# A change to a kernel

A Trainium2 kernel in raw Bass. Each change is traced through the code before it is run; then its result is given, and at the end why.

## The inputs

From the reference program:

~~~python
D_MODEL = 1024
BATCH = 1
SEQ = 512
DEPTH = 1
N_HEADS = 16
HEAD_DIM = 64
N_KV_GROUPS = 4
HEADS_PER_GROUP = N_HEADS // N_KV_GROUPS
CMP_BLOCK = 32
CMP_STRIDE = 16
CMP_HIDDEN = 256
SEL_BLOCK = 64
N_SELECT = 16
WINDOW = 512
NSA_Q_BLOCK = 64
FORCE = 1e4
CONV_DIM = D_MODEL
CONV_WIDTH = 3
N_MEM = 256
MEM_HEADS = 4
MEM_HEAD_DIM = D_MODEL // MEM_HEADS
REL_BUCKETS = 32
REL_MAX_DIST = 128
D_FF = 2816
EPS = 1e-6
NEG = -1e30
NSA_WIDTH = N_HEADS * HEAD_DIM
KV_WIDTH = N_KV_GROUPS * HEAD_DIM
MEM_WIDTH = MEM_HEADS * MEM_HEAD_DIM
IN_SPLITS = (NSA_WIDTH, 6 * KV_WIDTH, 3 * N_HEADS, 3 * CONV_DIM, MEM_WIDTH, 3 * D_MODEL)
IN_WIDTH = NSA_WIDTH + 6 * KV_WIDTH + 3 * N_HEADS + 3 * CONV_DIM + MEM_WIDTH + 3 * D_MODEL
CHUNK = 64
SWA_HEADS = 16
SWA_KV_HEADS = 2
SWA_HEAD_DIM = 64
SWA_GROUP = SWA_HEADS // SWA_KV_HEADS
SWA_WINDOW = 128
SWA_WIN_CHUNKS = SWA_WINDOW // CHUNK
SWA_BLOCK = 128
GLA_HEADS = 4
GLA_KEY_DIM = D_MODEL // 2
GLA_VAL_DIM = D_MODEL
def setup_inputs(seed=0):
    out = dict(first_inputs(seed))
    for name, value in second_inputs(seed + 1).items():
        if name != "x":
            out[name + "_2"] = value
    return out
def setup_inputs(seed=0):
    import zlib
    import numpy as np
    out = dict(_drawn_inputs(seed))
    spreads = {}
    factors = {'q_norm_g': 8.0,
     'k_norm_g': 8.0,
     'cmp_pe_k': 8.0,
     'cmp_pe_v': 4.072,
     'conv_b': 5.011,
     'mem_norm_g': 8.0,
     'mem_q_norm_g': 8.0,
     'mem_k_norm_g': 8.0,
     'ffn2_norm_g': 2.673,
     'norm_mix_w_2': 4.821,
     'b_gate_2': 8.0,
     'attn_sinks_2': 8.0,
     'gla_gate_b_2': 4.805,
     'gla_norm_w_2': 8.0,
     'norm_mem_q_w_2': 8.0,
     'norm_mem_kv_w_2': 8.0,
     'norm_ffn_w_2': 15.332,
     'norm_final_w_2': 8.06}
    for name, (base, spread) in spreads.items():
        noise = np.random.default_rng([zlib.crc32(name.encode()), seed]).standard_normal(out[name].shape)
        drawn = base * np.exp(spread * noise) if base else spread * noise
        out[name] = __import__('jax').numpy.asarray(drawn.astype(out[name].dtype))
    for name, factor in factors.items():
        out[name] = (out[name] * factor).astype(out[name].dtype)
    return out
~~~

## The kernel

This version passes the check below. Parts that the changes do not touch are left out, as marked.

~~~python
from contextlib import ExitStack
from itertools import chain
import numpy as np
import concourse.bass as bass
from concourse import mybir
F32 = mybir.dt.float32
F32R = mybir.dt.float32r
ALU = mybir.AluOpType
ACT = mybir.ActivationFunctionType
AX = mybir.AxisListType
P = 128
S = 512
D = 1024
FF = 2816
HF = FF // 2
KD = D // P
# ... lines 17 to 49 left out
    c[:, :P] = (t[:, None] > t[None, :]) & (t[:, None] // 64 == t[None, :] // 64)
    c[:64, P] = 1.0
    c[64:, P + 1] = 1.0
    return c
VECS = {}
_n = 0
for _name, _k in (("g1", 8), ("gmix", 8), ("g2", 8), ("gmem", 8), ("cw", 24), ("cb", 8), ("gq", 1), ("gk", 1),
                  ("gmq", 2), ("gmk", 2), ("gmix2", 8), ("bg2", 16), ("ggla", 2), ("gmemq2", 8),
                  ("gmemkv2", 8), ("gf2", 8), ("gfin", 8), ("pek", 16), ("pev", 16), ("sink", 16)):
    VECS[_name] = (_n, _k)
    _n += _k
# ... lines 61 to 66 stand in the diff
    def __init__(self, handle):
        self.handle, self.value, self.reached = handle, 0, {}
    def tick(self, *items, by=1):
        self.value += by
        for item in items:
            self.reached[item] = self.value
        return self.handle, by
    def at(self, item):
        return self.handle, self.reached.get(item, 0)
class Once:
    def __init__(self, eng):
        self.eng, self.met = eng, {}
    def wait_ge(self, handle, value):
        if value > self.met.get(handle.name, 0):
            self.met[handle.name] = value
            self.eng.wait_ge(handle, value)
class Count:
    def then_inc(self, handle, by):
        return self
    def wait_ge(self, handle, value):
        return self
# ... lines 88 to 91 left out
class Banks:
    def __init__(self, aps):
        self.aps, self.of, self.owner, self.turn, self.held = aps, {}, [None] * 8, {}, set()
        self.rings = {}
    def begin(self):
        self.owner, self.turn, self.held = [None] * 8, {}, set()
    def use(self, role, item, hold=False):
        ring = self.rings[role]
        n = self.turn.get(ring, 0)
        while ring[n % len(ring)] in self.held:
            n += 1
        self.turn[ring] = n + 1
        b = ring[n % len(ring)]
        before, self.owner[b] = self.owner[b], item
# ... lines 106 to 117 left out
        self.kind, self.number, self.tiles = kind, number, tiles
# ... lines 119 to 121 left out
    def __init__(self, steps, after=()):
        self.steps, self.after, self.ready, self.done = steps, after, 0.0, False
# ... lines 124 to 126 left out
class Work:
    def __init__(self):
        self.items, self.units, self.heads, self.tiles = [], [], [], []
        self.merged = set()
        self.later = []
        self.spent = 0.0
    def add(self, *item):
        self.items.append((item, len(self.units)))
        self.spent += 7 * (item[2] > 0) + 2 * (item[2] < 4) if item[0] == "gstate" else SMALL.get(item[0], 0)
    def unit(self, name, j, width=UNIT, off=0):
        self.units.append((name, j, width, off))
# ... lines 138 to 140 left out
    def add_units(self, kind, args, ns):
        self.items.append(((kind, *args, *ns), len(self.units)))
        self.spent += 13 if args[:1] == ("k",) else WIDE.get(kind, 24)
    def run(self, job):
        for wanted in job.steps:
            job.ready = self.spent + (wanted or 0)
            return
        job.done = True
    def able(self, jobs):
        jobs[:] = [job for job in jobs if not job.done]
        return [job for job in jobs if all(x.done for x in job.after)]
    def step(self, jobs):
        n = len(self.items)
        while len(self.items) == n:
            able = self.able(jobs)
            if not able:
                return
            ready = [job for job in able if job.ready <= self.spent]
            self.run(ready[0] if ready else min(able, key=lambda job: job.ready))
    def finish(self, job, jobs):
        while not job.done:
            others = [x for x in self.able(jobs) if x is not job and x.ready <= self.spent]
            self.run(job if job.ready <= self.spent or not others else others[0])
# ... lines 164 to 171 left out
def order():
    w = Work()
    tables = list(range(8))
    def ffn(f, ni, wa, wb, wo, oa, ob, nxt, jobs):
        for h in range(2):
            for m in range(KF):
# ... lines 178 to 189 left out
                if h:
                    w.step(jobs)
            for m in range(KD):
                a = w.unit(wo, h * KD + m, 6 * P)
                b = w.unit(wo, h * KD + m, 5 * P, 6 * P)
# ... lines 195 to 208 left out
    def conv(groups):
        for m in groups:
            for part, j in ((0, KD + m), (1, 2 * KD + m), (2, m)):
# ... lines 212 to 216 left out
            w.catch_up()
            w.lin("convg", m, name="w_merge", j=KD + m)
            w.later.append(lambda m=m: w.add("cmerge", m, w.first_merge(m)))
            yield
        w.catch_up()
    def wide(what, h):
        for q in range(2):
            w.lin("wide", what, h, q, name="w_mkv" if what == "k" else "w_qm", j=2 * h + q)
            yield 18 * q
        w.add("widestat", what, h)
# ... lines 227 to 233 stand in the diff
            hd.number = len(w.heads) - 1
            hd.pt = hd.number % 2
            hd.first = len(w.tiles)
# ... lines 237 to 243 stand in the diff
        unscaled = []
        def scale():
            while unscaled:
                w.add("scale", unscaled.pop(0))
        def fill():
            scale()
            before = w.spent
            w.step(jobs)
# ... lines 252 to 258 stand in the diff
                if i in hd.more.get("at", {}):
# ... lines 260 to 269 stand in the diff
            scale()
            if t < n:
                unscaled.append(base + t)
            if lag <= t < n + lag:
                w.add("rest", base + t - lag)
            w.catch_up(1)
            if t >= lag + vlag:
                hd, i = w.tiles[base + t - lag - vlag]
                if i == hd.tiles[-1]:
# ... lines 279 to 288 stand in the diff
        for q in range(2):
            w.lin("sq", g, q, name="w_q", j=2 * g + q)
            yield 16 * q
        w.add("sqstat", g)
        yield 24
        for q in range(2):
            w.add("sqfin", g, q)
            yield 10 + 8 * q
    def keys(half):
        for a, name in enumerate(("w_ks", "w_kw")):
# ... lines 299 to 331 left out
    def memory_branch():
# ... lines 333 to 343 left out
        f = Job(conv(range(EARLY)), [*k])
        last = Job(chain(queries(0), keys(0)), [*q, c, f])
        jobs = [k[0], q[0], *k[1:], v, c, last, f]
# ... lines 347 to 352 left out
        w.finish(k[0], jobs)
        heads = []
        for h in range(4):
            def prepare(h=h):
                w.finish(k[h], jobs)
                w.finish(q[h], jobs)
                if h < 3:
                    jobs.insert(0, q[h + 1])
            def before(h=h):
                if h == 0:
                    for job in (*k, v):
                        w.finish(job, jobs)
                for x in range(2):
                    w.lin("mgate", 2 * h + x, name="w_merge", j=2 * KD + 2 * h + x)
            def after(h=h):
# ... lines 368 to 374 stand in the diff
            w.lin("sv", half, j, name="w_v", j=2 * half + j)
            if j:
                w.add("svs", half)
            yield 0
    def one(*item):
        return lambda: w.add(*item)
    def both(f, g):
        def call():
            f()
            g()
        return call
    def sparse_branch(left):
        for r in range(4):
# ... lines 388 to 393 stand in the diff
        for g in range(4):
            def prepare(g=g):
                if g:
                    w.finish(own[g], jobs)
                if g == 2:
                    w.add("skput", 1, 0, 1)
                    w.add("skput", 1, 1, 1)
                if g < 3:
                    own[g + 1] = Job(chain(queries(2), keys(1)) if g == 1 else queries(g + 1))
                    jobs.insert(0, own[g + 1])
# ... lines 404 to 407 left out
            for r in range(4):
                for a in range(2):
# ... lines 410 to 415 left out
                        tables = one("table", g + 1, r - 1)
                        at[0] = both(at[0], tables) if 0 in at else tables
                    if g and (r, a) == (0, 0):
                        at[1] = one("table", g, 3)
                    if q == 3:
                        def before(p=p, g=g):
                            w.lin("sgate", 2 * g + p, name="w_merge", j=2 * g + p)
                        def after(p=p, g=g, n=len(w.heads) + len(heads)):
                            w.add("smerge", 2 * g + p, w.first_merge(2 * g + p), n)
                            if g == 1 and p == 1:
# ... lines 426 to 432 stand in the diff
        w.add("banks", OPEN)
        for k in range(KD):
            w.add("msplit", pj, k)
        for m in range(KD):
            w.lin("po", pj, m, name=name, j=m)
            w.add("norm", nxt, m)
            if m < 6:
                w.step(jobs)
        w.merged.clear()
    def gla():
# ... lines 443 to 488 left out
    def second_mixer():
# ... lines 490 to 501 left out
        own = [Job(qa(g)) for g in range(4)]
        w.run(own[0])
        w.add("vas")
        w.run(own[0])
        recur = Job(gla())
        w.run(recur)
        jobs = [recur]
        heads = []
        for g in range(4):
            def prepare(g=g):
                w.finish(own[g], jobs)
                if g < 3:
                    jobs.insert(0, own[g + 1])
            for r in range(4):
                more = dict(at={0: prepare}) if r == 0 else {}
# ... lines 517 to 523 stand in the diff
                w.add("banks", OPEN)
                w.add("mem2zero")
                jobs = [Job(chain(mem_norm(1), mem2_keys()))]
            for m in range(KD):
                w.lin("gout", br, m, name=name, j=m)
                w.lin("gateu", br, m, name="w_g2", j=br * KD + m)
                if br == 0:
                    if m == 5:
                        w.finish(recur, [])
                    w.add("osplit", m)
                w.add("gmerge", br, m, w.first_merge(m))
                w.step(jobs)
                w.catch_up()
        while w.able(jobs):
            w.step(jobs)
# ... lines 539 to 547 left out
        w.add("mv2s")
        yield
    def memory2(nxt):
        for q in range(2):
            w.lin("mq2", q, name="w_mq2", j=q)
            if q == 0:
                w.add("nstat", 4)
                w.add("nspread", 4)
            w.add("mq2s", q)
        heads = []
        for h in range(4):
# ... lines 559 to 565 stand in the diff
                n = w.unit("w_mmo", m // 4)
            w.add("mmo", m, n)
            w.add("norm", nxt, m)
    w.add("banks", OPEN)
    for k in range(KD):
        w.add("norm", 0, k)
    ffn(0, 0, "f1_in", "f1_in", "f1_out", 0, 2 * KF, 1, [Job(mem_norm(0))])
    w.add("spill", 0)
    sparse_branch(memory_branch())
    project_out("w_out", 0, 2, [])
    ffn(1, 2, "f2_in", "f2_in", "f2_out", 0, 2 * KF, 3, [])
# ... lines 577 to 583 left out
    for k in range(KD):
# ... lines 585 to 590 left out
def build(nc, A, out):
# ... lines 592 to 594 left out
    def sb(name, shape, dt=F32):
        return stack.enter_context(nc.sbuf_tensor("t_" + name, shape, dt))[:]
    base = (nc.sbuf_base + 31) // 32 * 32
    sb("arena", [P, ARENA + NRAW * UNIT])
    def place(name, at, cols, dt=F32):
        assert at + cols <= ARENA + NRAW * UNIT
        return nc.alloc_sbuf_tensor_at("t_" + name, [P, cols], dt, offset=base + 4 * at)[:]
    def f32(ap):
        return ap.bitcast(F32)
    raw = [place(f"raw{i}", ARENA + i * UNIT, UNIT) for i in range(NRAW)]
    wlo = [place(f"wlo{i}", ARENA + i * UNIT, UNIT, F32R) for i in range(NRAW)]
    whi = [sb(f"whi{i}", [P, UNIT], F32R) for i in range(NHI)]
    XT = sb("XT", [P, KD, S])
    XH = sb("XH", [P, KD, S], F32R)
    XL = sb("XL", [P, KD, S], F32R)
    RB = sb("RB", [P, S])
    cst = sb("cst", [P, C_END])
    vec = sb("vec", [P, NVEC])
# ... lines 613 to 620 stand in the diff
    MK = [place(f"MK{q}", 5120 + 2048 * q, 2048, F32R).rearrange("p (k n) -> p k n", k=8) for q in range(2)]
    MV = [place(f"MV{q}", 9216 + 2048 * q, 2048, F32R).rearrange("p (k n) -> p k n", k=2) for q in range(2)]
    MQ = [[place(f"MQ{d}{q}", 13312 + 1024 * (2 * d + q), 1024, F32R).rearrange("p (k n) -> p k n", k=2) for q in range(2)]
          for d in range(2)]
    PM = place("PM", 17408, 4096, F32R)
    ZER = place("ZER", 21504, 256)
    w2s = place("w2s", 21760, 384)
    MX = [place(f"MX{q}", 22528 + 2048 * q, 2048, F32R).rearrange("p (k n) -> p k n", k=8) for q in range(2)]
    C2 = place("C2", 22528, 2048).rearrange("p (g n) -> p g n", g=4)
    hid = [place(f"hid{q}", 24576 + q * 256, 256).rearrange("p (t g c) -> p t g c", t=2, g=4) for q in range(2)]
    CH = [[place(f"CH{q}{d}", 25728 + 1024 * q + 512 * d, 512, F32R).rearrange("p (k n) -> p k n", k=4) for d in range(2)]
          for q in range(2)]
    HS = place("HS", 22144, 256)
    KX = place("KX", 25088, 128)
    KQ = [place(f"KQ{q}", 25216 + q * P, P) for q in range(4)]
    TB = [place(f"TB{r}", 3072 + 512 * r, 512) for r in range(4)]
    VS = place("VS", 5120, 5120, F32R).rearrange("p (a c j n) -> p a c j n", a=2, c=2, j=4)
    PS = place("PS", 10240, 7040, F32R)
    PCT = [place(f"PCT{q}", 17280 + q * 512, 512, F32R) for q in range(2)]
    VC = [place(f"VC{q}", 18304 + q * 256, 256, F32R).rearrange("p (r n) -> p r n", r=2) for q in range(2)]
    PC = place("PC", 18816, 512).rearrange("p (i c) -> p i c", i=4)
    CB = [place(f"CB{q}", 19328 + q * S, S) for q in range(2)]
    CBS = [T[2:4]] * EARLY + [CB] * (KD - EARLY)
    QS = [place(f"QS{q}", (26624, 20480)[q], 2048, F32R).rearrange("p (h n) -> p h n", h=4) for q in range(2)]
# ... lines 645 to 652 stand in the diff
    GQ, KD_ = place("GQ", 3984, 512), place("KDt", 4496, 512)
    KDt = KD_.rearrange("p (i n) -> p i n", i=4)
    VN = place("VN", 5008, 1024).rearrange("p (i n) -> p i n", i=4)
    ST_ = place("ST", 6032, 512)
    ST = [ST_[:, q * 256:(q + 1) * 256] for q in range(2)]
    QS2 = [place(f"QW{q}", 6656 + 2048 * q, 2048, F32R).rearrange("p (h n) -> p h n", h=4) for q in range(2)]
    KS2 = place("KW", 10752, 2048, F32R).rearrange("p (g c n) -> p g c n", g=2, c=2)
    PW = place("PW", 12800, 4096, F32R)
    KFT = [place(f"KF{q}", 16896 + 512 * q, 512) for q in range(2)] + [T[4]]
    VW = place("VW", 17920, 2560, F32R)
    VS2 = VW.rearrange("p (c j n) -> p c j n", c=2, j=4)
    OAH, OAL = (place(f"OA{q}", 20480 + q * 4096, 4096, F32R).rearrange("p (k n) -> p k n", k=KD) for q in range(2))
    OGH, OGL = (place(f"OG{q}", 6656 + q * 4096, 4096, F32R).rearrange("p (k n) -> p k n", k=KD) for q in range(2))
    MEM2 = place("ME", 0, 2048).rearrange("p (k n) -> p k n", k=8)
    MX2 = [place(f"MY{q}", 14848 + q * 2048, 2048, F32R).rearrange("p (k n) -> p k n", k=8) for q in range(2)]
    MA2 = [place(f"MB{q}", 18944 + q * 256, 256) for q in range(3)]
    KM = place("KM", 2048, 2048, F32R).rearrange("p (g c n) -> p g c n", g=4, c=2)
    VM_ = place("VM", 4096, 2304, F32R)
    VM = VM_.rearrange("p (c j n) -> p c j n", c=2, j=2)
    ZER2 = place("ZER2", 6400, 256)
# ... lines 673 to 679 stand in the diff
    gqn = sb("gqn", [P, 6])
    vcn = sb("vcn", [P, 64])
    vch = sb("vch", [P, 64], F32R)
    csm = sb("csm", [P, 4, 4, 4])
    relx = sb("relx", [33, 16])
    negs = sb("negs", [P, 16])
    bg2 = sb("bg2", [P, 16])
    KC = [sb(f"kc{q}", [P, P], F32R) for q in range(2)]
    banks = Banks([stack.enter_context(nc.psum_tensor(f"bank{i}", [P, 512], F32))[:] for i in range(8)])
    xs = nc.dram_tensor("x_kept", [D, S], F32, kind="Internal").ap()
    SK = P * 641
    gs = nc.dram_tensor("rel_table", [16, SK], F32, kind="Internal").ap()
    ident = cst[:, C_ID:C_ID + P]
# ... lines 693 to 695 left out
    GL = RX[:, KF * S:2 * KF * S].rearrange("p (k n) -> p k n", k=KF)
    MEM = FX[:, 1024:3072].rearrange("p (k n) -> p k n", k=8)
    MA = [FX[:, 3328 + q * 256:3584 + q * 256] for q in range(3)]
    OH, G = FX[0:33, 4096:4736], FX[0:16, 4736:5376]
    hk = [hid[q].rearrange("p t g c -> p (t g c)")[:, t * P:(t + 1) * P] for q in range(2) for t in range(2)]
    MG2H, MG2L = OAH, OAL
    def ptile(kind, d, q):
        if kind == "mem":
            return PM[:, (2 * d + q) * 1024:(2 * d + q + 1) * 1024]
        if kind == "spa":
# ... lines 706 to 712 stand in the diff
            return ap[:, i * P:i * P + 1536].rearrange("p (j q) -> p j q", j=4)[:, 0:i + 1, 0:P]
        if hd.kind == "win":
            a, n = (0, P) if i == 0 else (256 * i - P, 256)
            return ap[:, a:a + n].rearrange("p (j q) -> p j q", q=P)
        return ap.rearrange("p (j q) -> p j q", j=2)[:, :, i * P:(i + 1) * P]
    def width(hd, i):
        if hd.kind == "spa":
            return (i + 1) * P
        return P if hd.kind == "win" and i == 0 else 256
    def score_bias(hd, i):
        if hd.kind == "spa":
            return TB[hd.more["r"]][:, 384 - 128 * i:512]
        if hd.kind == "win":
            return mask[:, P:256] if i == 0 else mask
        return ZER if hd.kind == "mem" else ZER2
    def sink(hd):
        return negs[:, 4 * hd.more["g"] + hd.more["r"]:4 * hd.more["g"] + hd.more["r"] + 1] if hd.kind == "win" else None
    def signal(name):
        return Signal(stack.enter_context(nc.semaphore("s_" + name)))
    full = signal("bank_full")
# ... lines 733 to 735 left out
    curve, calc, scaled = signal("curve_applied"), signal("vector_done"), signal("rows_scaled")
    zeroed, cleared = signal("zeroed"), signal("cleared")
    d_raw = [signal(f"d_raw{i}") for i in range(NRAW)]
    d_x = [signal(f"d_x{i}") for i in range(KD)]
    d_m = [signal(f"d_m{i}") for i in range(KD)]
    d_s = [signal(f"d_s{i}") for i in range(KD)]
    d_b = [signal(f"d_b{i}") for i in range(KD)]
    d_o = [signal(f"d_o{i}") for i in range(KD)]
# ... lines 744 to 746 left out
    def freed(item):
        for s in (evac, copied, x_lo, curve, calc):
# ... lines 749 to 760 left out
    def pe_program(e):
        on = Once(e)
# ... lines 763 to 781 left out
        def dense(item, n, xh, xl, ready, role="d", cols=S, nk=KD, k0=0, first=True, last=True):
# ... lines 783 to 808 left out
        def spread(item, r, nt, h0, h1, role="s"):
            b = take(role, item)
            n = h1 - h0
            wd = P // n
            for i in range(nt):
                for h in range(n):
                    f = mm(b[wd * h:wd * h + wd, i * P:(i + 1) * P],
                           r[:, i, h0 + h:h0 + h + 1].to_broadcast([P, wd]), ident, True, True)
# ... lines 817 to 852 left out
        def widestat(what, h):
            b = take("s", ("widestat", what, h))
            on.wait_ge(*curve.at(("wsq", what, h, 1)))
# ... lines 856 to 867 left out
        def score(t):
            hd, i = w.tiles[t]
            b = take("sc", ("score", t))
            wd = width(hd, i)
            o = b[:, 0:wd]
            s = slice(i * P, (i + 1) * P)
            if hd.kind == "mem":
# ... lines 875 to 880 left out
            elif hd.kind == "spa":
# ... lines 882 to 885 left out
                mm(o, l, KS[:, a, g % 2, 0, 0:wd], True, False)
                f = mm(o, l, KS[:, a, g % 2, 1, 0:wd], False, True)
            elif hd.kind == "win":
# ... lines 889 to 896 left out
                h = hd.more["h"]
                operand(("mq2", 1))
                operand(("mk2", 1))
                l = QM[:, h, s]
                mm(o, l, KM[:, h, 0, :], True, False)
                f = mm(o, l, KM[:, h, 1, :], False, True)
            f.then_inc(*full.tick(("score", t)))
        def turn(t):
            hd, i = w.tiles[t]
            wd = width(hd, i)
# ... lines 907 to 913 stand in the diff
            ph, pl = ptile(hd.kind, hd.pt, 0), ptile(hd.kind, hd.pt, 1)
            operand(("p", hd.last))
            if hd.kind == "mem":
                operand(("mv", 1, 1))
                h = hd.more["h"]
                for q in range(2):
                    o = take("ov", ("out", n, q))
                    c = slice((2 * h + q) * P, (2 * h + q + 1) * P)
                    for j in range(2):
                        f = three(o, MV[0][:, j, c], MV[1][:, j, c], ph[:, j * S:(j + 1) * S], pl[:, j * S:(j + 1) * S],
# ... lines 924 to 926 left out
            if hd.kind == "spa":
# ... lines 928 to 938 left out
            elif hd.kind == "win":
# ... lines 940 to 943 left out
                for j in range(4):
                    wd = 256 if j < 3 else P
                    f = three(o[:, j * P:j * P + wd], VS2[:, 0, j, c:c + P], VS2[:, 1, j, c:c + P],
                              ph[:, 256 * j:256 * j + wd], pl[:, 256 * j:256 * j + wd], r % 2 == 0 and j == 0, r % 2 == 1 and j == 3)
# ... lines 948 to 976 left out
        def hturn(q):
            b = take("d", ("hturn", q))
            on.wait_ge(*evac.at(("hs", q)))
            for ht in range(2):
                f = e.transpose(b[:, ht * P:ht * P + 124], HS[0:124, ht * P:(ht + 1) * P], ident[0:124, 0:124])
# ... lines 982 to 988 left out
        def kc2():
            b = take("s", ("kc2",))
            on.wait_ge(*curve.at(("kcsq",)))
# ... lines 992 to 999 left out
        def gnt():
            b = take("d", ("gn",))
            on.wait_ge(*curve.at(("ng",)))
            for i in range(4):
                f = e.transpose(b[:, i * P:(i + 1) * P], T[4][:, i * P:(i + 1) * P], ident)
# ... lines 1005 to 1007 left out
        def sqstat(g):
            on.wait_ge(*curve.at(("sqsq", g, 1)))
# ... lines 1010 to 1015 left out
        def skstat(half):
            on.wait_ge(*curve.at(("sksq", half, 1)))
# ... lines 1018 to 1038 left out
        def cturn(g):
            b = take("tp", ("cturn", g))
            on.wait_ge(*calc.at(("pcw", g)))
            for i in range(4):
                f = e.transpose(b[:, i * P:(i + 1) * P], PC[:, i, :], ident)
# ... lines 1044 to 1052 left out
        def flip(item, x):
            b = take("tp", item)
            for i in range(4):
                f = e.transpose(b[:, i * P:(i + 1) * P], x[:, i * P:(i + 1) * P], ident)
# ... lines 1057 to 1138 left out
        do = dict(banks=set_banks, nstat=nstat, nspread=nspread, memstat=memstat, ffa=ffa, ffb=ffb, ffo=ffo, conv=conv,
                  convg=convg, wide=wide, widestat=widestat, widefin=widefin, memv=memv, mgate=mgate, score=score,
                  turn=turn, values=values, rel=rel, kvc=kvc, cmp=cmp, hturn=hturn, kc1=kc1, kc2=kc2, vc=vc, ng=ng, gn=gnt, sq=sq,
# ... lines 1142 to 1148 left out
    def act_program(e):
        on = Once(e)
        def copy(o, i, **how):
            return e.activation(o, i, ACT.Copy, **how)
        def split(n):
            width = unit[n][2]
            on.wait_ge(*d_raw[n % NRAW].at(n))
            on.wait_ge(*full.at(("u", n - NHI)))
            copy(whi[n % NHI][:, 0:width], raw[n % NRAW][:, 0:width]).then_inc(*w_hi.tick(n))
        def norm(ni, k):
# ... lines 1159 to 1162 left out
            if GAIN[ni]:
                on.wait_ge(*d_vec.at(0))
                copy(XH[:, k, :], XT[:, k, :], scale=v(GAIN[ni], k)).then_inc(*x_hi.tick(("n", ni, k)))
# ... lines 1166 to 1168 left out
            e.activation(o, XT[:, k, :], ACT.Square).then_inc(*curve.tick(("nsq", ni, k)))
# ... lines 1170 to 1181 left out
        def memnorm(i, k):
# ... lines 1183 to 1185 left out
            copy((MX, MX2)[i][0][:, k, :], x, scale=v(("gmem", "gmemkv2")[i], k)).then_inc(*x_hi.tick(("m", i, k)))
            if k >= 3:
                on.wait_ge(*calc.at(("macc", i, k - 2)))
            e.activation(a[1 + k % 2] if k else a[0], x, ACT.Square).then_inc(*curve.tick(("msq", i, k)))
        def ffg(f, h, m):
# ... lines 1191 to 1194 left out
            e.activation(s, a, ACT.Silu).then_inc(*curve.tick(("silu", f, h, m)))
            on.wait_ge(*calc.at(("ffg", f, h, m)))
            copy(GH[:, m, :], a).then_inc(*x_hi.tick(("g", f, h, m)))
        def spill(i):
            for k in range(KD):
                on.wait_ge(*evac.at(("xt", (1, 3)[i], k)))
                e.dma_start(xs[k * P:(k + 1) * P, :], XT[:, k, :]).then_inc(*d_s[k].tick(i, by=16))
        def convg(m, n):
            on.wait_ge(*evac.at(("convg", m)))
            e.activation(CBS[m][1], CBS[m][1], ACT.Tanh, scale=0.5).then_inc(*curve.tick(("convt", m)))
        def wide(what, h, q, n):
# ... lines 1206 to 1224 left out
            e.activation(sq, b, ACT.Square).then_inc(*curve.tick(("wsq", what, h, q)))
            copy(x, b, scale=gain).then_inc(*copied.tick(("free", ("wide", what, h, q)), ("wx", what, h, q)))
# ... lines 1227 to 1232 left out
        def memvs(half):
            for i in range(2):
                on.wait_ge(*full.at(("memv", half, i)))
                on.wait_ge(*calc.at(("mr", 0)))
                copy(MV[0][:, i, half * 512:(half + 1) * 512], banks[("memv", half, i)],
                     scale=mem_r(0)[0][:, i:i + 1]).then_inc(*x_hi.tick(("mv", half, i)))
        def gate(item, g, bias=0.0):
            on.wait_ge(*evac.at(item))
            e.activation(g, g, ACT.Tanh, scale=0.5, bias=bias).then_inc(*curve.tick(item))
        def mgate(m, n):
            gate(("mgate", m), MG_T[m % 2])
        def sgate(m, n):
            gate(("sgate", m), T[4])
        def gateu(br, m, n):
            on.wait_ge(*calc.at(("bg2",)))
            gate(("gateu", br, m), T[m % 2], bg2[:, br * KD + m:br * KD + m + 1])
# ... lines 1249 to 1259 stand in the diff
        def turn(t):
            hd, i = w.tiles[t]
            wd = width(hd, i)
            src = banks[("turn", t)][:, 0:wd].rearrange("p (j q) -> p j q", j=wd // P)
            on.wait_ge(*full.at(("turn", t)))
            on.wait_ge(*full.at(("values", hd.number - 2)))
            copy(spot(hd, i, 0), src).then_inc(*x_hi.tick(("p", t)))
        def cmp(q, j, n):
            if j == 3:
                on.wait_ge(*full.at(("cmp", q, 3)))
                on.wait_ge(*full.at(("hturn", q - 1)))
                e.activation(HS[0:124, :], banks[("cmp", q)][0:124, 0:256], ACT.Tanh, scale=0.5).then_inc(*curve.tick(("hs", q)))
        def scaled_sq(b, sq, x, gain, sq_item, x_item, free):
            e.activation(sq, b, ACT.Square).then_inc(*curve.tick(sq_item))
            copy(x, b, scale=gain).then_inc(*copied.tick(x_item, ("free", free)))
# ... lines 1275 to 1283 left out
        def ng(n):
            on.wait_ge(*evac.at(("ng",)))
            e.activation(T[4], T[4], ACT.Tanh, scale=0.5).then_inc(*curve.tick(("ng",)))
# ... lines 1287 to 1319 left out
        def skput(half, a, gg):
            if half:
                on.wait_ge(*full.at(("score", SPA0 + 32 * gg + 31)))
            for z in (slice(0, 64), slice(64, 128)):
                copy(KS[z, a, gg, 0, :], T[2 + a][64 * gg:64 * gg + 64, :]).then_inc(*x_hi.tick(("skp", half, a, gg)))
        def value_halves(o, src, scale, item):
            copy(o, src, scale=scale).then_inc(*x_hi.tick(item))
# ... lines 1327 to 1336 left out
        def csoft(g, i):
# ... lines 1338 to 1340 left out
            e.activation(sc, sc, ACT.Exp, scale=-1.0).then_inc(*curve.tick(("cexp", g, i)))
# ... lines 1342 to 1351 left out
        def msplit(pj, k):
            on.wait_ge(*calc.at(("merged", pj, k, PARTS[pj])))
            on.wait_ge(*full.at(LAST[pj]))
            copy((MGH, MG2H)[pj][:, k, :], XT[:, k, :], scale=0.5).then_inc(*x_hi.tick(("mg", pj, k)))
# ... lines 1356 to 1363 left out
        def vas():
            on.wait_ge(*full.at(("vat",)))
            on.wait_ge(*zeroed.at("win"))
# ... lines 1367 to 1386 left out
        def gexp(h):
            on.wait_ge(*calc.at(("gmin", h)))
            e.activation(GB, GB, ACT.Exp).then_inc(*curve.tick(("gexp", h)))
        def gln(h):
            on.wait_ge(*calc.at(("gone", h)))
            e.activation(GB, GB, ACT.Ln).then_inc(*curve.tick(("gln", h)))
        def gcum(h):
            on.wait_ge(*full.at(("gtot", h)))
            e.activation(GB, banks[("gcum", h)], ACT.Exp, scale=1.0 / 16).then_inc(*curve.tick(("de", h), ("free", ("gcum", h))))
            if h:
                on.wait_ge(*evac.at(("st", h - 1, 7)))
            e.activation(AGD, banks[("gtot", h)][:, 0:8], ACT.Exp, scale=1.0 / 16).then_inc(
                *curve.tick(("ag", h), ("free", ("gtot", h))))
# ... lines 1400 to 1405 left out
        def gsq(h):
            on.wait_ge(*full.at(("give", h, 7)))
            for q in range(2):
                e.activation((ST_, KD_)[q], banks[("go", h, q)], ACT.Square).then_inc(*curve.tick(("gsq", h, q)))
        def gg(h, q, n):
            on.wait_ge(*evac.at(("ggx", h, q)))
            on.wait_ge(*d_s[2 * h + q].at(1))
            e.activation(XT[:, 2 * h + q, :], T[2 + q], ACT.Tanh, scale=0.5).then_inc(*curve.tick(("ggs", h, q)))
# ... lines 1414 to 1439 left out
        do = dict(norm=norm, memload=memload, memnorm=memnorm, ffg=ffg, spill=spill, convg=convg,
                  wide=wide, widefin=widefin, memvs=memvs, mgate=mgate, sgate=sgate,
                  gateu=gateu, weigh=weigh, turn=turn, rel=rel, table_out=table_out, cmp=cmp, kc1=kc1, kc2=kc2, vc=vc, ng=ng, sq=sq,
# ... lines 1443 to 1446 left out
        for (kind, *args), upto in w.items:
            while n < min(upto - 1 + NHI, len(unit)):
# ... lines 1449 to 1452 left out
    def dve_program(e):
        on = Once(e)
        parts = {}
        def split(n):
            width = unit[n][2]
            on.wait_ge(*w_hi.at(n))
            e.tensor_tensor(wlo[n % NRAW][:, 0:width], raw[n % NRAW][:, 0:width], f32(whi[n % NHI][:, 0:width]),
# ... lines 1460 to 1463 left out
        def low_scaled(o, x, scale, hi, item, *more):
            on.wait_ge(*x_hi.at(item))
            e.scalar_tensor_tensor(o, x, scale, f32(hi), ALU.mult, ALU.subtract).then_inc(*x_lo.tick(item, *more))
# ... lines 1467 to 1495 left out
        def norm(ni, k):
            if GAIN[ni]:
                low_scaled(XL[:, k, :], XT[:, k, :], v(GAIN[ni], k), XH[:, k, :], ("n", ni, k))
            on.wait_ge(*curve.at(("nsq", ni, k)))
# ... lines 1500 to 1511 left out
        def memnorm(i, k):
# ... lines 1513 to 1515 left out
            on.wait_ge(*curve.at(("msq", i, k)))
# ... lines 1517 to 1527 left out
        def ffg(f, h, m):
            a, s = T[2 * m % 4], T[2 * m % 4 + 1]
            times(a, ("ffa", f, h, m), ("ffat", f, h, m))
            on.wait_ge(*curve.at(("silu", f, h, m)))
# ... lines 1532 to 1562 left out
        def added(pj, m):
            n = parts.get((pj, m), 0)
            return calc.at(("merged", pj, m, n)) if n > 1 else evac.at(("merged", pj, m, 1))
        def merge(m, pj, first, g, gated, o, *done):
            on.wait_ge(*curve.at(gated))
# ... lines 1568 to 1572 left out
            else:
# ... lines 1574 to 1576 left out
                on.wait_ge(*added(pj, m))
# ... lines 1578 to 1591 left out
            for q in range(2):
                on.wait_ge(*copied.at(("wx", what, h, q)))
                e.tensor_tensor(x[q], x[q], banks[("widefin", what, h)][:, 0:cols], ALU.mult).then_inc(
                    *evac.tick(("wn", what, h, q), *([("free", ("widefin", what, h))] if q else [])))
            for q in range(2):
                o, hi = (MK[z][:, 2 * h + q, :] if what == "k" else MQ[h % 2][z][:, q, :] for z in (1, 0))
                on.wait_ge(*evac.at(("wn", what, h, q)))
                low(o, x[q], hi, ("m" + what, h, q))
        def memvs(half):
            for i in range(2):
                c = slice(half * 512, (half + 1) * 512)
# ... lines 1603 to 1608 stand in the diff
        def gateu(br, m, n):
            times(T[m % 2], ("gateu", br, m), ("gateu", br, m))
        def mmerge(h, q, first):
            on.wait_ge(*full.at(("out", h, q)))
            merge(2 * h + q, 0, first, MG_T[q], ("mgate", 2 * h + q), banks[("out", h, q)], ("free", ("out", h, q)))
        def smerge(m, first, n):
            on.wait_ge(*full.at(("values", n)))
            merge(m, 0, first, T[4], ("sgate", m), banks[("out", n - 3)], ("free", ("out", n - 3)))
        def gmerge(br, m, first):
            on.wait_ge(*full.at(("gout", br, m)))
            if br == 0:
                on.wait_ge(*x_hi.at(("oa", 1, m)))
                on.wait_ge(*x_lo.at(("oa", 1, m)))
            merge(m, 1, first, T[m % 2], ("gateu", br, m), banks[("gout", br, m)], ("free", ("gout", br, m)), ("gm", br, m))
        def weigh(t):
            hd, i = w.tiles[t]
# ... lines 1625 to 1632 stand in the diff
                on.wait_ge(*d_mask.at(0))
# ... lines 1634 to 1645 stand in the diff
                e.tensor_tensor(s[:, 3:4], s[:, 1:2], s[:, 2:3], ALU.add).then_inc(*calc.tick(("sum", t)))
                on.wait_ge(*calc.at(("sum", t)))
                src = s[:, 3:4]
            e.reciprocal(s[:, 4:5], src).then_inc(*calc.tick(("rc", t)))
        def rest(t):
            hd, i = w.tiles[t]
            wd = width(hd, i)
            src = banks[("turn", t)][:, 0:wd].rearrange("p (j q) -> p j q", j=wd // P)
            low(spot(hd, i, 1), src, spot(hd, i, 0), ("p", t), ("free", ("turn", t)))
        def rel():
            for q in range(2):
# ... lines 1657 to 1680 left out
        def cmp(q, j, n):
            if j == 3:
                on.wait_ge(*curve.at(("hs", q)))
# ... lines 1684 to 1740 left out
        def skput(half, a, gg):
            on.wait_ge(*copied.at(("kht", half, a)))
            if half:
                on.wait_ge(*full.at(("score", SPA0 + 32 * gg + 31)))
# ... lines 1745 to 1756 left out
        def csoft(g, i):
            n, sc = cpart(i)
            if i == 0:
# ... lines 1760 to 1762 left out
                if g:
                    on.wait_ge(*added(0, 2 * g - 1))
# ... lines 1765 to 1774 left out
        def cnorm(g, i):
            n, sc = cpart(i)
            on.wait_ge(*curve.at(("cexp", g, i)))
# ... lines 1778 to 1804 left out
        def winzero():
            on.wait_ge(*full.at(("ffo", 1, 0, 0)))
            e.memset(f32(VW), 0.0)
            e.memset(AL, 1.0).then_inc(*zeroed.tick("win"))
# ... lines 1809 to 1831 left out
        def alr(n):
            on.wait_ge(*full.at(("alr",)))
            on.wait_ge(*zeroed.at("win"))
# ... lines 1835 to 1845 left out
        def gone(h):
            on.wait_ge(*curve.at(("gexp", h)))
            e.tensor_scalar(GB, GB, 1.0, None, ALU.add).then_inc(*calc.tick(("gone", h)))
        def glog(h):
            on.wait_ge(*curve.at(("gln", h)))
            e.scalar_tensor_tensor(GB, GA, 0.0, GB, ALU.min, ALU.subtract).then_inc(*calc.tick(("gg", h)))
        def gkt(h):
            on.wait_ge(*full.at(("gkt", h)))
            on.wait_ge(*curve.at(("de", h)))
            e.tensor_tensor(KD_, banks[("gkt", h)], GB, ALU.mult).then_inc(*evac.tick(("kd", h), ("free", ("gkt", h))))
        def gstate(h, p):
            for c in (2 * p, 2 * p + 1) if p < 4 else ():
# ... lines 1858 to 1861 left out
                else:
                    on.wait_ge(*curve.at(("ag", h)))
# ... lines 1864 to 1871 left out
        def ggate(h, q):
            on.wait_ge(*curve.at(("ggs", h, q)))
            e.scalar_tensor_tensor(T[2 + q], XT[:, 2 * h + q, :], 1.0, T[2 + q], ALU.add, ALU.mult).then_inc(
                *calc.tick(("ggs", h, q)))
        def gsq(h):
            for q in range(2):
                m = 2 * h + q
                on.wait_ge(*calc.at(("ggs", h, q)))
                on.wait_ge(*curve.at(("gsq", h, q)))
# ... lines 1881 to 1929 left out
        e.memset(ZER, 0.0).then_inc(*zeroed.tick("mem"))
# ... lines 1931 to 1936 left out
        do = dict(norm=norm, nstat=nstat, nspread=nspread, memnorm=memnorm, memstat=memstat, ffg=ffg, ffo=ffo, conv=conv, tap=tap, cmerge=cmerge,
                  convg=convg, widestat=widestat, widefin=widefin, memvs=memvs, mgate=mgate, sgate=sgate,
                  gateu=gateu, mmerge=mmerge, smerge=smerge, gmerge=gmerge, weigh=weigh, scale=scale, rest=rest,
# ... lines 1940 to 1943 left out
                  mem2zero=mem2zero, mv2s=mv2s, mq2s=mq2s, mmo=mmo, final=final)
        n = 0
        for (kind, *args), upto in w.items:
            while n < min(upto - 1 + NHI, len(unit)):
                split(n)
                n += 1
            if kind in do:
                do[kind](*args)
    def pool_program(e):
        on = Once(e)
# ... lines 1954 to 1960 stand in the diff
                k = 3 * (4 * hd.more["g"] + hd.more["r"]) + 1 + hd.more["a"]
                e.tensor_scalar(p, p, r, gn[:, i, k:k + 1], ALU.mult, ALU.mult).then_inc(*scaled.tick(t))
            else:
                e.tensor_scalar(p, p, r, None, ALU.mult).then_inc(*scaled.tick(t))
        def hidzero():
            on.wait_ge(*full.at(("memv", 1, 1)))
            for q in range(2):
                e.memset(hk[2 * q], 0.0)
                e.memset(hk[2 * q + 1], 0.0).then_inc(*cleared.tick("hid"))
        def sparsezero():
# ... lines 1971 to 1975 left out
        do = dict(scale=scale, hidzero=hidzero, sparsezero=sparsezero)
# ... lines 1977 to 1979 left out
    def sp_program(e):
        on = Once(e)
        def load(n):
            name, j, width, off = unit[n]
# ... lines 1984 to 1990 left out
            else:
                e.dma_start(raw[n % NRAW][:, 0:width], A[name][j, :, off:off + width]).then_inc(*d_raw[n % NRAW].tick(n, by=16))
# ... lines 1993 to 2008 left out
        for k in range(KD):
# ... lines 2010 to 2014 left out
        for (kind, *args), upto in w.items:
            while n < min(upto + NRAW, len(unit)):
# ... lines 2017 to 2020 left out
        for k in range(KD):
            on.wait_ge(*d_o[k].at(0))
    WIN0 = next(h.number for h in w.heads if h.kind == "win")
    MM20 = next(h.number for h in w.heads if h.kind == "mm2")
    SPAH = next(h.number for h in w.heads if h.kind == "spa")
    SPA0 = next(h.first for h in w.heads if h.kind == "spa")
    PARTS = (3, 2)
    LAST = (("score", SPA0 + 127), ("gout", 0, 7))
# ... lines 2029 to 2036 left out
    signals = [full, w_hi, w_lo, x_hi, x_lo, evac, copied, curve, calc, scaled, zeroed, cleared, *d_raw, *d_x, *d_m, *d_s, *d_b, *d_o,
# ... lines 2038 to 2049 left out
def kernel(**inputs):
# ... lines 2051 to 2068 left out
    d = {
        "xT": x["x"].T, "memT": x["mem"].T, "memT2": x["mem_2"].T,
# ... lines 2071 to 2117 left out
~~~

## The check

Each version is built for the chip and then run in the instruction-level simulator with its race detector on. The run must end, and the outputs must be finite and agree with the reference within bounds. A version can fail by a data race, a semaphore race, a deadlock, NaN or inf, wrong values, a read of memory that it has not written, or a refusal by the build. The simulator fills memory that was never written with NaN and refuses most reads of bytes that still belong to an earlier tile. The race detector takes semaphore waits and drains, with what follows from them, as order. Queue order serves between TensorE's matmuls and transposes, except in the row-tile case below; on another engine it does not order a compute instruction's write after an earlier compute instruction's read, whatever the distance. It also counts as data races, when nothing orders them, two engines on one PSUM bank and 32-partition quadrant, reads included; two matmuls from different row tiles of one tiling mode into one bank and quadrant; and two Pool instructions in which different Q7 cores both read or both write the same 16 partitions, the cores being counted from each operand's start partition. A wait on an engine's compute instruction covers its earlier compute instructions. Most reads of SBUF or PSUM bytes last written under another tensor's name are refused, padding included.

## Change 1, to the kernel above

~~~diff
--- before.py
+++ after.py
@@ -61,6 +61,7 @@
 NVEC = _n
 UNIT = 1024
 EARLY = 2
+RING = 6
 NHI = 3
 NRAW = 4
 class Signal:
@@ -227,7 +228,7 @@
         yield 24
         w.add("widefin", what, h)
         yield 18
-    def attend(heads, jobs, rate, lag=3, vlag=2):
+    def attend(heads, jobs, total=0, lag=4, vlag=2):
         base = len(w.tiles)
         for hd in heads:
             w.heads.append(hd)
@@ -237,7 +238,7 @@
             w.tiles += [(hd, i) for i in hd.tiles]
             hd.last = len(w.tiles) - 1
         n = len(w.tiles) - base
-        due, scored = 0.0, {}
+        start, own, due, scored = w.spent, 0.0, 0.0, {}
         def width(t):
             hd, i = w.tiles[base + t]
             return (i + 1) * P if hd.kind == "spa" else 256
@@ -252,7 +253,7 @@
             w.catch_up(1)
             return w.spent - before
         for t in range(n + lag + vlag):
-            while lag <= t < n + lag and w.able(jobs) and rate and w.spent - scored[t - lag] < 9 + width(t - lag) / 56:
+            while lag <= t < n + lag and w.able(jobs) and w.spent - scored[t - lag] < 9 + width(t - lag) / 56:
                 due -= fill()
             if t < n:
                 hd, i = w.tiles[base + t]
@@ -260,10 +261,12 @@
                     hd.more["at"][i]()
                 w.add("score", base + t)
                 scored[t] = w.spent
+                own += width(t) / 128 * (1.6 if hd.kind == "mem" else 0.54)
                 w.spent += width(t) / 128 * (1.6 if hd.kind == "mem" else 0.54)
             if lag <= t < n + lag:
                 u = t - lag
                 w.add("turn", base + u)
+                own += width(u) / 128 * 0.5
                 w.spent += width(u) / 128 * 0.5
             if t < n:
                 w.add("weigh", base + t)
@@ -279,10 +282,11 @@
                     if "before" in hd.more:
                         hd.more["before"]()
                     w.add("values", hd.number)
+                    own += {"spa": 8, "mem": 12, "win": 6, "mm2": 6}[hd.kind]
                     w.spent += {"spa": 8, "mem": 12, "win": 6, "mm2": 6}[hd.kind]
                     if "after" in hd.more:
                         hd.more["after"]()
-            due += rate if t < n else 12
+            due += max(total - due - (w.spent - start - own), 0) / max(n + 2 - t, 1)
             while due > 8 and w.able(jobs):
                 due -= fill()
     def queries(g):
@@ -368,7 +372,7 @@
                 for x in range(2):
                     w.add("mmerge", h, x, w.first_merge(2 * h + x))
             heads.append(Head("mem", h, range(4), h=h, at={0: prepare}, before=before, after=after))
-        attend(heads, jobs, 36)
+        attend(heads, jobs, 600)
         return [job for job in jobs if not job.done]
     def values_of(half):
         for j in range(2):
@@ -388,6 +392,7 @@
             w.add("table", 0, r)
         w.add("sparsezero")
         jobs = [*left, Job(values_of(0)), Job(conv(range(EARLY, KD)))]
+        spent = w.spent
         for job in jobs[:-1]:
             w.finish(job, jobs)
         heads, own = [], {}
@@ -426,7 +431,7 @@
                                 w.finish(Job(values_of(1)), [])
                         more = dict(before=before, after=after)
                     heads.append(Head("spa", 0, range(4), g=g, r=r, a=a, p=p, q=q, at=at, **more))
-        attend(heads, jobs, 5.6)
+        attend(heads, jobs, 4 * 24 * (KD - EARLY) + 3 * 60 + 60 + 26 + 8 * 24 - (w.spent - spent))
         while w.able(jobs):
             w.step(jobs)
     def project_out(name, pj, nxt, jobs):
@@ -517,7 +522,7 @@
                 if r % 2:
                     more["after"] = lambda g=g, r=r: w.add("oa", 2 * g + r // 2)
                 heads.append(Head("win", 0, range(4), g=g, r=r, **more))
-        attend(heads, jobs, 13)
+        attend(heads, jobs, 830)
         for br, name in ((0, "w_ao"), (1, "w_go")):
             if br:
                 w.finish(recur, [])
@@ -559,7 +564,7 @@
             more = dict(after=lambda h=h: w.add("om", h // 2)) if h % 2 else {}
             heads.append(Head("mm2", h, range(4), h=h, **more))
         w.add("banks", HEADA)
-        attend(heads, [], 0)
+        attend(heads, [])
         w.add("banks", OPEN)
         for m in range(KD):
             if m % 4 == 0:
@@ -613,8 +618,7 @@
     T = [sb(f"tmp{i}", [P, S]) for i in range(5)]
     FX = place("FX", 0, 5632)
     RX = place("RX", 6656, 22016, F32R)
-    ss = [place(f"ss{q}", q * 512, 512) for q in range(2)]
-    pp = [place(f"pp{q}", 1024 + q * 512, 512) for q in range(4)]
+    pp = [place(f"pp{q}", 512 * q, 512) for q in range(RING)]
     WK = [[place(f"wk{h}{q}", 3072 + 256 * (2 * h + q), 256) for q in range(2)] for h in range(4)]
     WQ = [[place(f"wq{h}{q}", (27776, 3072)[h] + 512 * q, 512) for q in range(2)] for h in range(2)]
     MG_T = [place(f"mg{q}", 4096 + 512 * q, 512) for q in range(2)]
@@ -645,8 +649,7 @@
     KS = place("KS", 22528, 4096, F32R).rearrange("p (a g c n) -> p a g c n", a=2, g=2, c=2)
     MGH, MGL = (place(f"MG{q}", 20480 + q * 4096, 4096, F32R).rearrange("p (k n) -> p k n", k=KD) for q in range(2))
     mask = place("mask", 0, 256)
-    ss2 = [place(f"sw{q}", 256 + 256 * q, 256) for q in range(2)]
-    pp2 = [place(f"pw{q}", 768 + 256 * q, 256) for q in range(4)]
+    pp2 = [place(f"pw{q}", 256 + 256 * q, 256) for q in range(RING)]
     gcst, AGD = place("gcst", 1792, 130), place("AGD", 1928, 8)
     AL, lrw = place("AL", 1936, 512)[0:17, :], place("lrw", 2448, 512)[0:17, :]
     GA, GB = (place(f"GA{q}", 2960 + q * S, S) for q in range(2))
@@ -673,7 +676,7 @@
     QM = place("QM", 6656, 2048, F32R).rearrange("p (h n) -> p h n", h=4)
     P2 = place("P2", 8704, 4096, F32R)
     OM = [place(f"OM{q}", 12800 + q * 1024, 1024, F32R).rearrange("p (k n) -> p k n", k=2) for q in range(2)]
-    sa = [sb(f"sa{i}", [P, 8]) for i in range(6)]
+    sa = [sb(f"sa{i}", [P, 8]) for i in range(RING)]
     sn = [sb(f"sn{i}", [P, 8, 16]) for i in range(4)]
     rn = sb("rn", [P, 9 * 8])
     gn = sb("gn", [P, 4, 48])
@@ -706,7 +709,7 @@
             return PS[:, (2 * d + q) * 1664:(2 * d + q) * 1664 + 2048]
         return (PW if kind == "win" else P2)[:, (2 * d + q) * 1024:(2 * d + q + 1) * 1024]
     def spare(hd, t):
-        return (ss2[t % 2], pp2[t % 4]) if hd.kind in ("win", "mm2") else (ss[t % 2], pp[t % 4])
+        return (pp2 if hd.kind in ("win", "mm2") else pp)[t % RING]
     def spot(hd, i, q):
         ap = ptile(hd.kind, hd.pt, q)
         if hd.kind == "spa":
@@ -907,7 +910,7 @@
             b = take("tp", ("turn", t))
             on.wait_ge(*scaled.at(t))
             for j in range(wd // P):
-                f = e.transpose(b[:, j * P:(j + 1) * P], spare(hd, t)[1][:, j * P:(j + 1) * P], ident)
+                f = e.transpose(b[:, j * P:(j + 1) * P], spare(hd, t)[:, j * P:(j + 1) * P], ident)
             f.then_inc(*full.tick(("turn", t)))
         def values(n):
             hd = w.heads[n]
@@ -1249,11 +1252,10 @@
         def weigh(t):
             hd, i = w.tiles[t]
             wd = width(hd, i)
-            s = sa[t % 6]
-            x, p = spare(hd, t)
+            s = sa[t % RING]
+            p = spare(hd, t)[:, 0:wd]
             on.wait_ge(*evac.at(("we", t)))
-            on.wait_ge(*full.at(("turn", t - 4)))
-            e.activation(p[:, 0:wd], x[:, 0:wd], ACT.Exp, scale=-1.0, bias=s[:, 0:1],
+            e.activation(p, p, ACT.Exp, scale=-1.0, bias=s[:, 0:1],
                          accum_out=s[:, 1:2]).then_inc(*curve.tick(("ex", t)))
             if hd.kind == "win":
                 e.activation(s[:, 2:3], sink(hd), ACT.Exp, scale=-1.0, bias=s[:, 0:1]).then_inc(*curve.tick(("ex", t)))
@@ -1603,6 +1605,8 @@
                 low_scaled(MV[1][:, i, c], banks[("memv", half, i)], mem_r(0)[0][:, i:i + 1], MV[0][:, i, c],
                            ("mv", half, i), ("free", ("memv", half, i)))
         def mgate(m, n):
+            if m > 1:
+                on.wait_ge(*added(0, m - 2))
             times(MG_T[m % 2], ("mgate", m), ("mgate", m))
         def sgate(m, n):
             times(T[4], ("sgate", m), ("sgate", m))
@@ -1625,8 +1629,8 @@
             wd = width(hd, i)
             start = sink(hd) if hd.kind == "win" else 3.0e38
             on.wait_ge(*full.at(("score", t)))
-            on.wait_ge(*curve.at(("ex", t - 2)))
-            on.wait_ge(*scaled.at(t - 6))
+            on.wait_ge(*full.at(("turn", t - RING)))
+            on.wait_ge(*scaled.at(t - RING))
             if hd.kind == "spa":
                 on.wait_ge(*d_tb[hd.more["r"]].at(hd.more["g"]))
             if hd.kind == "win":
@@ -1634,12 +1638,12 @@
                 on.wait_ge(*calc.at(("negs",)))
             if hd.kind in ("mem", "mm2"):
                 on.wait_ge(*zeroed.at({"mem": "mem", "mm2": "mem2"}[hd.kind]))
-            e.tensor_tensor_reduce(out=spare(hd, t)[0][:, 0:wd], in0=banks[("score", t)][:, 0:wd], in1=score_bias(hd, i), scale=1.0,
-                                   scalar=start, op0=ALU.add, op1=ALU.min, accum_out=sa[t % 6][:, 0:1]).then_inc(
+            e.tensor_tensor_reduce(out=spare(hd, t)[:, 0:wd], in0=banks[("score", t)][:, 0:wd], in1=score_bias(hd, i), scale=1.0,
+                                   scalar=start, op0=ALU.add, op1=ALU.min, accum_out=sa[t % RING][:, 0:1]).then_inc(
                 *evac.tick(("we", t), ("free", ("score", t))))
         def scale(t):
             hd, i = w.tiles[t]
-            s = sa[t % 6]
+            s = sa[t % RING]
             on.wait_ge(*curve.at(("ex", t)))
             src = s[:, 1:2]
             if hd.kind == "win":
@@ -1954,7 +1958,7 @@
         def scale(t):
             hd, i = w.tiles[t]
             wd = width(hd, i)
-            p, r = spare(hd, t)[1][:, 0:wd], sa[t % 6][:, 4:5]
+            p, r = spare(hd, t)[:, 0:wd], sa[t % RING][:, 4:5]
             on.wait_ge(*calc.at(("rc", t)))
             if hd.kind == "spa":
                 on.wait_ge(*calc.at(("gn",)))
~~~

### Trace

1. The hunks in order.
   - `RING = 6` is added.
   - `attend` takes `total` in place of `rate`, and `lag` goes 3 to 4.
   - `start` and `own` are new, and the `rate` test leaves the filler loop. `own` adds up score, turn and values cost. `due` now grows by the work left over the trips left.
   - The calls pass 600, a sum less the work spent, 830, and nothing.
   - `ss`/`pp` become six `pp` slots of 512 words. `ss2`/`pp2` become six `pw` slots of 256 words.
   - `sa` has RING entries.
   - `spare` returns one tile. PE turn, ACT weigh, DVE weigh and Pool scale use it in place.
   - ACT weigh loses its wait on `turn(t-4)`. DVE weigh swaps `ex(t-2)` for `turn(t-6)` and keeps `scaled(t-6)`.
   - `mgate` gains a wait on `added(0, m-2)`.

2. Space. The old `ss` was 0..1023 and `pp` 1024..3071. The new `pp[5]` ends at 3072, where `TB` and `wk` start. The old `ss2` and `pp2` covered 256..1791. The new `pw5` is 1536..1791, and `gcst` starts at 1792. Mask keeps 0..255. The footprint is the same, and a spa tile of at most 512 words fits, as does a win tile of 256.

3. `attend` by hand, relative t. Trip 0: score(0), weigh(0). Trip 4: score(4), turn(0), weigh(4), scale(3), rest(0). Trip 6: score(6), turn(2), weigh(6), scale(5), rest(2), and the values test looks at tile 0. Trip 9 looks at tile 3, the last of head 0, so values(0) is issued. For n=16 the last trip is 21, where values(3) is issued. All turns and values are emitted.

4. Can weigh(t) wait for something later? `turn(t - RING)` is emitted at trip t-2. At t=6, turn(0) came at trip 4. It waits for `scaled(0)`, that for `rc(0)`, and DVE emits scale(0) at trip 1. Each link points to an earlier item, so no cycle forms. For t below 6, `at` gives 0 for a missing item. At the mem/spa border, t=16 waits for turn(10), long emitted.

5. Slot reuse in place. DVE weigh(6) overwrites `pp[0]`. Earlier accesses are DVE weigh(0), ACT exp(0), Pool scale(0) and PE turn(0). `on.wait_ge(*full.at(("turn", t - RING)))` covers the PE read. That read followed `scaled.at(0)`, Pool followed `rc(0)`, and DVE followed `ex(0)`. ACT's in-place exp waits for `evac.at(("we", t))`, which inherits the chain, so the lost `turn(t-4)` wait is not missed. The middle trip t=70 has slot 4 and waits for turn(64), the same slot.

6. Statistics. `sa[t % 6]` column 0 is rewritten after `scaled(t-6)`, hence after the exp that read it as bias. For win the second exp also ticks `("ex", t)`, and the later value is the one kept in `reached`. Column 4 is written by `reciprocal` after weigh(t) has waited for Pool's read. Column 1 is written by ACT after `we(t)`, which follows DVE's read in scale(t-6).

7. Legality. The DVE op has one PSUM input and one SBUF input, with output in SBUF. Pool touches SBUF only. ACT reads and writes the same SBUF addresses one for one.

8. Do the P tiles survive the larger lag? ACT turn of head k's first tile waits for values(k-2). With four tiles a head, that is emitted at first(k)-5+6 = first(k)+1, before the turn at first(k)+4. The order holds, and rest follows through x_hi.

9. New DVE writes over MEM (1024..3071): `pp[2..5]` at t=2..5. ACT and DVE read MEM in memnorm. Weigh(2) waits for `full score(2)`; the score needs the wide keys, which come from the normed matmuls on `x_hi`/`x_lo` items of memnorm. Later ACT ticks (`wx`) cover the Square reads. The full wait carries all of this.

10. Phase change to win. `pw` bytes lie over `pp[0..3]`. Weigh(144) waits for score(144); a wait on a PE instruction covers turn(143) and its predecessors, and through them Pool. `pw` is then written by DVE before ACT reads it under the same name. For mm2, MEM2 (0..2047) lies under `pw`, and the score wait again covers its readers. The mask load and the MEM2 load have hidden waits. Mask used to lie over `ss[0]` and now lies over `pp[0]`, whose last readers are Pool and PE. The neighbouring `gcst` already lay over an old `pp` slot, but this does not prove the mask wait.

11. `mgate`: m=2h+x waits for `added(0, 2(h-1)+x)`. After(h-1) emitted mmerge before before(h), so `parts` is at least 1 and the item is earlier on DVE. The wait cannot stall, and it orders the MG_T rewrite after the merge's read.

12. Is `T[4]` safe with no such wait in `sgate`? Two sgates are four heads, or 16 tiles, apart. Between them scale(t) waits for `ex(t)`, which follows `we(t)` and so covers earlier DVE work. That orders the rewrite. In `csoft`, `added(0, 2*g-1)` depends on the emission order against smerge(2g-1), which moves from first(g)+4 to first(g)+5. Where csoft is emitted is left out. A hook on tile first(g)+5 would now come ahead of the merge, but nothing printed places one there.

13. Pacing. `due` is never fed a negative amount, and the remaining-trip divisor is at least 1. The filler loops end when `able` is empty; with `[]` none runs. Prepare hooks still finish the needed jobs before their scores, so pacing moves work without dropping it. QS for g+1 begins only at g's first score, with g-1's scores already emitted.

14. Weighing. No printed line breaks. The riskiest new access is the in-place DVE write of slot t%6, closed by `full.at(("turn", t - RING))`. What remains is the hidden mask-load wait, which would show as a data race, and csoft's place against the later smerge. The forecast is a pass.

Verdict before the run: it passes the check (chance of passing: 77 in 100).

### Result

The version passed the check.

## Why change 1 passed

A near version failed with a data race:

~~~text
RaceCondition: Single-core race (core 0)
WRITE(t_mg0_77) without proper synchronization with prior op READ(t_mg0_77) which is DVE instruction #591, but this WRITE is only synchronized with DVE instructions through #590.
Prior Instruction I-18665 : DVE TensorScalarPtr wait:S[s_d_s4]>=16 out=[dt.float32@t_XT_set+2048:[[4096, 128], [1, 512]]] in=[dt.float32@t_mg0_77_set:[[512, 128], [1, 512]], 1, dt.float32@bank7_set:[[512, 128], [1, 512]]] op0=AluOpType.add reverse0=False op1=AluOpType.mult reverse1=False apply_transpose=False is_tensor_scalar_addr=False is_scalar_tensor_tensor=True is_tensor_tensor_scan=False negate_second_output=False  update:S[s_bank_evacuated]++1
[cut]
~~~

From that version to this one:

~~~diff
--- before.py
+++ after.py
@@ -1606,4 +1606,6 @@
                            ("mv", half, i), ("free", ("memv", half, i)))
         def mgate(m, n):
+            if m > 1:
+                on.wait_ge(*added(0, m - 2))
             times(MG_T[m % 2], ("mgate", m), ("mgate", m))
         def sgate(m, n):
~~~

The easiest break was the reuse of the two `MG_T` buffers at the tail of the memory heads. The near version's message names a write to `t_mg0_77` not ordered after DVE instruction #591, a merge. That merge's output offset 2048 is k = 4, since 2048 / 512 = 4, so the reader is mmerge of head 2, and the unordered write is very likely `times(MG_T[m % 2], ...)` for m = 6.

With 16 tiles and `lag=4, vlag=2`, head 2 (last tile 11) merges at trip 17 and head 3 rewrites at trip 21. The last weigh is at trip 15 and the last scale at trip 16 at the latest (`fill` calls `scale()` too), so no `ex` wait lies after the merge, and `rest` waits only on ACT's split. Other cover could come only from filler jobs or bank reuse, and the new pacing moves that filler. Head 2's merge was already past the last weigh with lag 3 (trip 16), so filler or bank waits likely protected it there; no message shows which.

`on.wait_ge(*added(0, m - 2))` waits for exactly that merge, for both buffers. It names an earlier DVE item, so it cannot stall. The rule comes from the check and the message: on DVE, queue order does not order a write after an earlier read.

On a chip. No chip run of this version is shown, and a pass in the simulator leaves that open.

The trace in hindsight. The forecast was right. Step 11 decided it: the new `mgate` wait orders the `MG_T` rewrite after the merge and points backwards. It did not show why the wait is needed: at trips 17 to 21 no weigh remains. Step 14 instead ranked the in-place slot `t%6` as riskiest. Steps 3 and 4 are loose in one point: they put each DVE scale one trip after its weigh, but `fill` calls `scale()` first, so with filler at hand and `due > 8` it comes in the weigh's own trip. The order they argue from still stands. The other slot, trip and address counts recompute as written. The mask-load order (step 10) and the place of `csoft` (step 12) rested on left-out lines; the pass settles both for the simulator.

To carry over. When a software pipeline's lag or filler pacing changes, list every buffer whose reuse on DVE was ordered only by waits of neighbouring work, and check the last head's drain trips, where weigh and scale have ended, for an explicit wait.
